# A change to a kernel

A Trainium2 kernel in Tile. Each change is traced through the code before it is run; then its result is given, and at the end why.

## The inputs

From the reference program:

~~~python
D_MODEL = 1024
BATCH = 1
SEQ = 256
DEPTH = 2
GRID_W = 64
CTX_LEN = 256
HEAD_DIM = 64
EPS = 1e-6
NEG = -1e30
N_MOD = 6
SCALE = HEAD_DIM ** -0.5
ROPE_HALF = HEAD_DIM // 2
ROPE_AXIS_FREQS = ROPE_HALF // 2
ROPE_THETA = 10000.0
SWA_Q_HEADS = 8
SWA_KV_HEADS = 2
SWA_GROUP = SWA_Q_HEADS // SWA_KV_HEADS
WINDOW = 128
BLOCK = 128
SWA_WIDTH = SWA_Q_HEADS * HEAD_DIM
SWA_KV_WIDTH = SWA_KV_HEADS * HEAD_DIM
DIFF_HEADS = 4
DIFF_V_DIM = 2 * HEAD_DIM
DIFF_QK_WIDTH = DIFF_HEADS * 2 * HEAD_DIM
DIFF_WIDTH = DIFF_HEADS * DIFF_V_DIM
ATTN_IN = SWA_WIDTH + 2 * SWA_KV_WIDTH + 2 * DIFF_QK_WIDTH + DIFF_WIDTH
POOL_WINDOWS = (2, 4, 8, 16)
POOL_GROUPS = 4
POOL_WIDTH = D_MODEL // 2
POOL_GDIM = POOL_WIDTH // POOL_GROUPS
LRU_WIDTH = D_MODEL // 2
LRU_BLOCKS = 8
LRU_BDIM = LRU_WIDTH // LRU_BLOCKS
CONV_W = 4
CONV_LEFT = CONV_W // 2
LRU_C = 8.0
REC_IN = POOL_WIDTH + 2 * LRU_WIDTH
MIX_WIDTH = SWA_WIDTH + DIFF_WIDTH
PEER_HEADS = 8
PEER_NKEYS = 128
PEER_QDIM = 256
~~~

The reference program's inputs, by name, type and shape:

~~~text
x: float32 [1, 256, 1024]
c: float32 [1, 1024]
ctx: float32 [1, 256, 1024]
c_ctx: float32 [1024]
w_mod: float32 [2, 1024, 6144]
b_mod: float32 [2, 6144]
norm_mix: float32 [2, 1024]
norm_ffn: float32 [2, 1024]
w_out: float32 [2, 1024, 1024]
attn_w_in: float32 [1, 1024, 2304]
swa_sink: float32 [1, 8]
diff_lambda: float32 [1, 4, 64]
diff_subln: float32 [1, 128]
rec_w_in: float32 [1, 1024, 1536]
pool_w: float32 [1, 4, 128, 128]
pool_scale: float32 [1, 512]
lru_conv_w: float32 [1, 4, 512]
lru_conv_b: float32 [1, 512]
lru_wa: float32 [1, 2, 8, 64, 64]
lru_ba: float32 [1, 2, 512]
lru_wx: float32 [1, 2, 8, 64, 64]
lru_bx: float32 [1, 2, 512]
lru_lambda: float32 [1, 2, 512]
peer_wq: float32 [2, 1024, 2048]
peer_subkeys: float32 [2, 8, 2, 128, 128]
peer_u: float32 [2, 16384, 1024]
peer_v: float32 [2, 16384, 1024]
final_norm: float32 [1024]
~~~

## The kernel

This version passes the check below. Parts that the changes do not touch are left out, as marked.

~~~python
import math
from contextlib import ExitStack
import concourse.bass as bass
import concourse.tile as tile
from concourse import mybir
F32 = mybir.dt.float32
F32R = mybir.dt.float32r
BF16 = mybir.dt.bfloat16
F16 = mybir.dt.float16
I32 = mybir.dt.int32
U32 = mybir.dt.uint32
AF = mybir.ActivationFunctionType
OP = mybir.AluOpType
AX = mybir.AxisListType
PSUM = bass.MemoryType.PSUM
DRAM = bass.MemoryType.DRAM
D = 1024
P = 128
C = D // P
LC = 256
LL = 256
T = LC + LL
EPS = 1e-6
HD = 64
SC = HD ** -0.5
LAM0 = 0.8 - 0.6 * math.exp(0.0)
NK = 128
TOPK = 16
HEADS = 8
JB = 8
TG = 16
WSC = 2.0 ** 14
PACE = 1.04
XU = 20
KT = 3
NPQ = 8
NPB = 20
NQL = 3
NBL = 6
LOW = -3.0e38
POOLW = (2, 4, 8, 16)
class Trunk:
    def __init__(self, tc, a):
        self.tc, self.nc, self.a = tc, tc.nc, a
        self.es = ExitStack()
    def pool(self, es, name, bufs=1, space=None, **kw):
        if space is not None:
            kw["space"] = space
        return es.enter_context(self.tc.tile_pool(name=name, bufs=bufs, **kw))
    def setup(self):
# ... lines 51 to 53 left out
        self.hp = self.pool(self.es, "acts")
        self.sm = self.pool(self.es, "small", 2)
        self.dram = self.pool(self.es, "scratch", 1, DRAM)
        self.ct = k.tile([P, C, 2], F32, name="ct")
        nc.sync.dma_start(self.ct, a["ccT"])
        self.XT = k.tile([P, C, T], F32, name="XT")
        nc.scalar.activation(self.ct, self.ct, AF.Silu)
        self.bm = k.tile([P, 2, 48], F32, name="bm")
        nc.gpsimd.dma_start(self.bm, a["bmod"])
        self.nw = k.tile([P, 5, C], F32, name="nw")
        nc.gpsimd.dma_start(self.nw, a["norms"])
        it = k.tile([P, P], F32, name="it")
        nc.gpsimd.iota(it, pattern=[[1, P]], base=0, channel_multiplier=-1,
                       allow_small_or_imprecise_dtypes=True)
        self.ident = k.tile([P, P], F32, name="ident")
        nc.vector.tensor_scalar(self.ident, it, 0.0, None, op0=OP.is_equal)
        self.iota = k.tile([P, P], F32, name="iota")
        nc.gpsimd.iota(self.iota, pattern=[[1, P]], base=0, channel_multiplier=0,
                       allow_small_or_imprecise_dtypes=True)
        self.iota16 = k.tile([P, P], F16, name="iota16")
        nc.vector.tensor_copy(self.iota16, self.iota)
        self.ones1 = k.tile([P, 1], F32, name="ones1")
        nc.vector.memset(self.ones1, 1.0)
        self.mv = [k.tile([P, 48, 2], F32, name=f"mv{l}") for l in range(2)]
    def mod_dots(self, l, n, ss=(0, 1)):
        nc = self.nc
        r = self.mp.tile([P, D], F32, tag="wm", name="wm", bufs=2)
        nc.sync.dma_start(r, self.a["wmodT"][l, n])
        for s in ss:
            j = self.mp.tile([P, D], F32, tag="modjunk", name="mj", bufs=1)
            nc.vector.scalar_tensor_tensor(j, r, 1.0, self.cb[:, s], op0=OP.mult, op1=OP.mult,
                                           accum_out=self.mv[l][:, n, s:s + 1])
    def mod_first(self, ps):
        nc = self.nc
        acc = [ps.tile([P, 2, T], F32, tag="S", name=f"macc{i}") for i in range(2)]
        for c in range(C):
            for x in range(2):
                r = self.w.tile([P, D], F32, tag="raw", name="wm0", bufs=4)
# ... lines 92 to 98 left out
    def mod_pool(self, es, l):
        nc = self.nc
        self.mp = self.pool(es, f"modp{l}", side="right")
        self.cb = self.mp.tile([P, 2, D], F32, name="cb")
        nc.sync.dma_start(self.cb, bass.AP(tensor=self.a["cc"].tensor, offset=self.a["cc"].offset,
                                           ap=[[0, P], [1, 2 * D]]))
        nc.scalar.activation(self.cb, self.cb, AF.Silu)
    def mod_first_fin(self, ps):
        nc, acc = self.nc, self.macc
        row = self.hp.tile([2, 4, T], F32, tag="hl", name="mrow")
        for x in range(2):
            for y in range(2):
                if y:
                    nc.vector.tensor_copy(row[:, x * 2 + y], acc[x][:2, y])
                else:
                    nc.scalar.activation(row[:, x * 2 + y], acc[x][:2, y], AF.Copy)
        pt = ps.tile([P, 16, 2], F32, tag="sm", name="pmt")
        for n in range(16):
            nc.tensor.transpose(pt[:, n], row[:, n // 4, (n % 4) * P:(n % 4 + 1) * P], self.ident[:2, :2])
        nc.vector.tensor_copy(self.mv[0][:, :16], pt)
        for m in range(2):
            self.mod_fin(0, m)
    def mod_fin(self, l, m, ss=(0, 1)):
        nc = self.nc
        v = self.mv[l][:, m * 8:m * 8 + 8, ss[0]:ss[-1] + 1]
        b = self.bm[:, l, m * 8:m * 8 + 8][:, :, None].to_broadcast([P, 8, len(ss)])
        nc.vector.tensor_tensor(v, v, b, op=OP.add)
        if m in (1, 4):
            w = self.nw[:, (l if m == 1 else 2 + l)][:, :, None].to_broadcast([P, 8, len(ss)])
            nc.vector.tensor_scalar(v, v, 1.0, None, op0=OP.add)
            nc.vector.tensor_tensor(v, v, w, op=OP.mult)
    def mvec(self, l, m, c, s):
        return self.mv[l][:, m * 8 + c, s:s + 1]
    def rsqrt(self, y, x):
        V = self.nc.vector
        V.tensor_scalar(y.bitcast(I32), x.bitcast(I32), -0.5, 1597463007.0, op0=OP.mult, op1=OP.add)
        t = self.sm.tile(list(y.shape), F32, tag="rt", name="rt")
        for _ in range(3):
            V.tensor_tensor(t, y, y, op=OP.mult)
            V.scalar_tensor_tensor(t, t, -0.5, x, op0=OP.mult, op1=OP.mult)
            V.scalar_tensor_tensor(y, t, 1.5, y, op0=OP.add, op1=OP.mult)
    def sq_acc(self, tot, c, t0, t1, eng=None):
        nc, n = self.nc, t1 - t0
        sq = tot if c == 0 else self.tp.tile([P, LL], F32, tag="tot", name="sq", bufs=4)[:, :n]
        nc.scalar.activation(sq, self.XT[:, c, t0:t1], AF.Square)
        if c:
            (eng or nc.vector).tensor_tensor(tot, tot, sq, op=OP.add)
    def new_tot(self):
        return self.tp.tile([P, LL], F32, tag="tot", name="tot", bufs=4)
    def norm_rs(self, pq, tot, start=True):
        nc, n = self.nc, tot.shape[-1]
        nt = n // P
        for i in range(nt):
            nc.tensor.matmul(pq[:, i:i + 1], tot[:, i * P:(i + 1) * P], self.ones1, start=start, stop=True,
                             skip_group_check=not start)
        ms = self.sm.tile([P, nt], F32, tag="ms", name="ms")
        nc.vector.tensor_scalar(ms, pq, 1.0 / D, EPS, op0=OP.mult, op1=OP.add)
        rs = self.sm.tile([P, nt], F32, tag="rs", name="rs")
        self.rsqrt(rs, ms)
        return rs
    def norm_rb(self, np_, pb, rs, start=True):
        nc, nt = self.nc, rs.shape[-1]
        for i in range(nt):
            nc.tensor.matmul(pb[:, i * P:(i + 1) * P], rs[:, i:i + 1].to_broadcast([P, P]), self.ident,
                             start=start, stop=True, skip_group_check=not start)
        rb = np_.tile([P, nt * P], F32, tag="rb", name="rb")
        nc.vector.tensor_copy(rb, pb)
        return rb
    def norm_bcast(self, ps, np_, t0, t1, tot=None):
        nc, n = self.nc, t1 - t0
        if tot is None:
            tot = np_.tile([P, n], F32, tag="tot", name="tot")
            for c in range(C):
                sq = tot if c == 0 else np_.tile([P, n], F32, tag="hy", name="sq", bufs=3)
                nc.scalar.activation(sq, self.XT[:, c, t0:t1], AF.Square)
                if c:
                    nc.vector.tensor_tensor(tot, tot, sq, op=OP.add)
        rs = self.norm_rs(ps.tile([P, n // P], F32, tag="sm", name="pq"), tot)
        return self.norm_rb(np_, ps.tile([P, n], F32, tag="mm", name="pb"), rs)
    def h_tiles(self):
        return (self.hp.tile([P, C, T], F32R, tag="hh", name="hh"),
                self.hp.tile([P, C, T], F32R, tag="hl", name="hl"))
    def make_h(self, ps, l, half, t0, t1, out=None, o0=0, mid=None, tot=None):
        nc, n = self.nc, t1 - t0
        with ExitStack() as es:
            np_ = self.pool(es, f"norm{l}{half}{t0}")
            rb = self.norm_bcast(ps, np_, t0, t1, tot)
            if mid:
                mid()
            h = out or self.h_tiles()
            for c in range(C):
                self.h_chunk(np_, l, half, c, h, rb, t0, t1, o0)
        return tuple(x[:, :, o0:o0 + n] for x in h)
    def h_chunk(self, np_, l, half, c, h, rb, t0, t1, o0, dve=(2, 5)):
        nc, n = self.nc, t1 - t0
        hh, hl = (x[:, c, o0:o0 + n] for x in h)
        y = np_.tile([P, n], F32, tag="hy", name="hy", bufs=3)
# ... lines 196 to 201 left out
        if dve:
            nc.vector.tensor_copy(hh, y)
        else:
            nc.scalar.activation(hh, y, AF.Copy)
        (nc.vector if c in dve else nc.gpsimd).tensor_tensor(hl, y, hh.bitcast(F32), op=OP.subtract)
    def split(self, hi, lo, x):
        self.nc.scalar.activation(hi, x, AF.Copy)
        self.nc.vector.tensor_tensor(lo, x, hi.bitcast(F32), op=OP.subtract)
    def load_split(self, src, lo_engine=None, hi_dve=False):
        nc = self.nc
        r = self.w.tile([P, D], F32, tag="raw", name="wr", bufs=4)
        nc.sync.dma_start(r, src)
        hi = self.w.tile([P, D], F32R, tag="whi", name="whi", bufs=3)
        lo = self.w.tile([P, D], F32R, tag="wlo", name="wlo", bufs=3)
        if hi_dve:
            nc.vector.tensor_copy(hi, r)
        else:
            nc.scalar.activation(hi, r, AF.Copy)
        (lo_engine or nc.vector).tensor_tensor(lo, r, hi.bitcast(F32), op=OP.subtract)
        return hi, lo
    def mm3(self, out, w, h, t0, t1, cs=range(C)):
        nc = self.nc
        (whi, wlo), (hh, hl) = w, h
        for c in cs:
            s = slice(c * P, (c + 1) * P)
            nc.tensor.matmul(out, whi[:, s], hh[:, c, t0:t1], start=c == 0, stop=False)
            nc.tensor.matmul(out, whi[:, s], hl[:, c, t0:t1], start=False, stop=False)
            nc.tensor.matmul(out, wlo[:, s], hh[:, c, t0:t1], start=False, stop=c == C - 1)
    def w_out(self, ps, l, mix, t0, t1):
        nc, n = self.nc, t1 - t0
        for d in range(C):
            w = self.load_split(self.a["w_out"][l, d])
            p = ps.tile([P, n], F32, tag="mm", name="po")
            self.mm3(p, w, mix, 0, n)
            for s in range(2):
                u0, u1 = max(t0, s * LC), min(t1, (s + 1) * LC)
                if u0 < u1:
                    x = self.XT[:, d, u0:u1]
                    nc.vector.scalar_tensor_tensor(x, p[:, u0 - t0:u1 - t0], self.mvec(l, 2, d, s), x,
                                                   op0=OP.mult, op1=OP.add)
    def attention(self):
        nc, a = self.nc, self.a
        with ExitStack() as es:
            ps = self.pool(es, "psA", 2, PSUM)
            self.mod_first(ps)
            h = self.make_h(ps, 0, 0, 0, T, mid=lambda: self.mod_first_fin(ps))
            ap = self.pool(es, "attn")
            cos = ap.tile([P, LL], F32, name="cos")
            sin = ap.tile([P, LL], F32, name="sin")
            msk = ap.tile([P, 2, P], BF16, name="msk")
            ib = ap.tile([P, P], BF16, name="ib")
            nc.vector.tensor_copy(ib, self.ident)
            nc.gpsimd.dma_start(cos, a["cos"])
            nc.gpsimd.dma_start(sin, a["sin"])
            nc.gpsimd.dma_start(msk, a["mask"])
            sink = ap.tile([P, 8], F32, name="sink")
            nc.gpsimd.dma_start(sink, bass.AP(tensor=a["sink"].tensor, offset=a["sink"].offset,
                                            ap=[[0, P], [1, 8]]))
            sub = ap.tile([P, P], F32, name="sub")
            nc.gpsimd.dma_start(sub, bass.AP(tensor=a["subln"].tensor, offset=a["subln"].offset,
                                           ap=[[0, P], [1, P]]))
            with ExitStack() as es2:
                wk = self.pool(es2, "projw", 2)
                self.mod_pool(es2, 0)
                lv = self.mp.tile([P, 4, HD], F32, name="lv")
                nc.gpsimd.dma_start(lv, bass.AP(tensor=a["dlam"].tensor, offset=a["dlam"].offset,
                                                ap=[[0, P], [1, 4 * HD]]))
                self.project(ps, ap, wk, h, cos, sin)
                e2 = ap.tile([P, 2], F32, name="e2")
                for i in range(2):
                    j = wk.tile([P, HD], F32, tag="lj", name="lj")
                    nc.vector.scalar_tensor_tensor(j, lv[:, 2 * i], 1.0, lv[:, 2 * i + 1], op0=OP.mult,
                                                           op1=OP.mult, accum_out=e2[:, i:i + 1])
                nc.scalar.activation(e2, e2, AF.Exp)
                nlam = ap.tile([P, 1], F32, name="nlam")
                nc.vector.tensor_tensor(nlam, e2[:, 1:2], e2[:, 0:1], op=OP.subtract)
                nc.vector.tensor_scalar(nlam, nlam, -LAM0, None, op0=OP.add)
                nc.vector.tensor_scalar(sub, sub, 1.0 - LAM0, None, op0=OP.mult)
            for m in range(2, 5):
                self.mod_fin(0, m)
            self.hf = self.h_tiles()
            mix = tuple(x[:, :, LC:] for x in self.hf)
            cst = (sink, msk, ib, sub, nlam)
            wk = self.pool(es, "attw", 2)
            for _ in self.att_seg(ps, wk, 0, mix, cst):
                pass
            self.w_out(ps, 0, mix, 0, LC)
            hc = self.make_h(ps, 0, 1, 0, LC, self.hf)
            f = self.u_fill(ps, hc)
            for _ in self.att_seg(ps, wk, 1, mix, cst):
                next(f, None)
            self.w_out(ps, 0, mix, LC, T)
            for _ in f:
                pass
            self.make_h(ps, 0, 1, LC, T, self.hf, LC)
    def u_step(self, ps, l, j, h, t0, t1, raw=False):
        nc, n = self.nc, t1 - t0
        w = self.load_split(self.a["uT"][l, j], nc.gpsimd, raw)
        p = ps.tile([P, n], F32, tag="mm", name="pu")
        self.mm3(p, w, h, t0, t1)
        g = self.w.tile([P, T], F32, tag="gel", name="gel", bufs=3)[:, :n]
        nc.scalar.activation(g, p, AF.Copy if raw else AF.Gelu)
        nc.scalar.dma_start(self.Gd[l][j][:, t0:t1], g)
    def u_fill(self, ps, h):
        for j in range(XU):
            self.u_step(ps, 0, j, h, 0, LC, True)
            yield
    def project(self, ps, ap, wk, h, cos, sin):
        nc, a = self.nc, self.a
        qk = []
        vt = ap.tile([P, 4, 4, P], F32, name="vt")
        vh = ap.tile([P, 4, 4, HD], F32R, name="vh")
        vl = ap.tile([P, 4, 4, HD], F32R, name="vl")
        for x in (vh, vl):
            nc.gpsimd.memset(x.bitcast(F32), 0.0)
        rest = [(0, n) for n in range(16, 40)]
        for nt in range(18):
            w = self.load_split(a["w_in"][nt], nc.gpsimd)
            p = ps.tile([P, T], F32, tag="mm", name="pp")
            self.mm3(p, w, h, 0, T)
            if nt < 13:
                hi = ap.tile([P, T], F32R, name=f"qh{nt}")
                lo = ap.tile([P, T], F32R, name=f"ql{nt}")
                qk.append((hi, lo))
                self.split(hi[:, :LC], lo[:, :LC], p[:, :LC])
                sw = wk.tile([P, LL], F32, tag="sw", name="sw")
                for b in range(4):
                    nc.scalar.activation(sw[b * 32:(b + 1) * 32],
                                         p[(b ^ 1) * 32:(b ^ 1) * 32 + 32, LC:], AF.Copy)
                nc.vector.tensor_tensor(sw, sw, sin, op=OP.mult)
                o = wk.tile([P, LL], F32, tag="ro", name="ro")
                nc.vector.tensor_tensor(o, p[:, LC:], cos, op=OP.mult)
                nc.vector.tensor_tensor(o, o, sw, op=OP.add)
                nc.vector.tensor_copy(hi[:, LC:], o)
                nc.gpsimd.tensor_tensor(lo[:, LC:], o, hi[:, LC:].bitcast(F32), op=OP.subtract)
            else:
                o = wk.tile([P, T], F32, tag="vT", name="vT")
                nc.scalar.activation(o, p, AF.Copy)
                pt = ps.tile([P, 4, P], F32, tag="sm", name="ptv")
                for b in range(4):
                    nc.tensor.transpose(pt[:, b], o[:, b * P:(b + 1) * P], self.ident)
                if nt == 13:
                    self.split(vh[:, :, 0::3], vl[:, :, 0::3], pt.rearrange("p b (i e) -> p b i e", i=2))
                else:
                    nc.vector.tensor_copy(vt[:, :, nt - 14], pt)
            for _ in range(2):
                if rest:
                    self.mod_dots(*rest.pop(0))
        self.vt, self.vs, self.qk = vt, (vh, vl), qk
    def scores(self, ps, tt, pr, nk, cst):
        nc, qk, swa = self.nc, self.qk, pr < 4
        t = slice(tt * P, (tt + 1) * P)
        (qh, ql), (kh, kl) = (qk[pr], qk[4]) if swa else (qk[pr + 1], qk[pr + 5])
        mask = swa and tt >= 2
        S = ps.tile([P, 2, T], F32, tag="S", name="S")[:, :, :nk]
        for n, (x, y) in enumerate(((qh, kh), (qh, kl), (ql, kh))):
            for i in range(2):
                r = slice(i * HD, i * HD + HD)
                nc.tensor.matmul(S[:, i], x[r, t], y[r, :nk], start=n == 0, stop=n == 2 and not mask)
        if mask:
            mb = 3 if tt == 2 else 2
            for i in range(2):
                nc.tensor.matmul(S[:, i, mb * P:(mb + 1) * P], cst[2], cst[1][:, tt - 2], start=False, stop=True)
        return S
    def softmax(self, wk, S, pr, nk, cst):
        nc, swa = self.nc, pr < 4
        mx = wk.tile([P, 2], F32, tag="mx", name="mx", bufs=4)
        nc.vector.tensor_reduce(mx, S, axis=AX.X, op=OP.max)
        if swa:
            sk = cst[0][:, pr:pr + 5:4]
            nc.vector.scalar_tensor_tensor(mx, mx, SC, sk, op0=OP.mult, op1=OP.max)
            nc.vector.tensor_scalar(mx, mx, -1.0, None, op0=OP.mult)
        else:
            nc.vector.tensor_scalar(mx, mx, -SC, None, op0=OP.mult)
        E = wk.tile([P, 2, T], F32, tag="E", name="E")[:, :, :nk]
        sume = wk.tile([P, 2], F32, tag="sume", name="sume", bufs=4)
        for i in range(2):
            nc.scalar.activation(E[:, i], S[:, i], AF.Exp, bias=mx[:, i:i + 1], scale=SC,
                                 accum_out=sume[:, i:i + 1])
        if swa:
            se = wk.tile([P, 2], F32, tag="se", name="se", bufs=4)
            nc.vector.tensor_tensor(se, sk, mx, op=OP.add)
            nc.scalar.activation(se, se, AF.Exp)
            nc.vector.tensor_tensor(sume, sume, se, op=OP.add)
        nc.vector.reciprocal(sume, sume)
        if not swa:
            nc.vector.tensor_tensor(sume[:, 1:2], sume[:, 1:2], cst[4], op=OP.mult)
        nc.vector.tensor_scalar(E[:, 0], E[:, 0], sume[:, 0:1], None, op0=OP.mult)
        if swa:
            nc.vector.tensor_scalar(E[:, 1], E[:, 1], sume[:, 1:2], None, op0=OP.mult)
        else:
            nc.vector.scalar_tensor_tensor(E[:, 0], E[:, 1], sume[:, 1:2], E[:, 0], op0=OP.mult, op1=OP.add)
        return E
    def att_seg(self, ps, wk, seg, mix, cst):
        nc = self.nc
        mh, ml = mix
        nk = LC * (seg + 1)
        nb = nk // P
        vh, vl = self.vs
        def transp(E, i):
            pt = ps.tile([P, 4, P], F32, tag="sm", name="pt")[:, :nb]
            for b in range(nb):
                nc.tensor.transpose(pt[:, b], E[:, i, b * P:(b + 1) * P], self.ident)
            return pt
        for pr in range(4):
            hi = [wk.tile([P, 4, LC], F32R, tag="PTh", name=f"PTh{i}")[:, :nb] for i in range(2)]
            lo = [wk.tile([P, 4, LC], F32R, tag="PTl", name=f"PTl{i}")[:, :nb] for i in range(2)]
            for x in range(2):
                E = self.softmax(wk, self.scores(ps, seg * 2 + x, pr, nk, cst), pr, nk, cst)
                for i in range(2):
                    to = slice(x * P, (x + 1) * P)
                    self.split(hi[i][:, :, to], lo[i][:, :, to], transp(E, i))
                yield
            po = ps.tile([P, LC], F32, tag="mm", name="poT")
            for i in range(2):
                for b in range(nb):
                    first, last = i + b == 0, i + b == nb
                    x, y = vh[:, b, 2 * i:2 * i + 2], vl[:, b, 2 * i:2 * i + 2]
                    nc.tensor.matmul(po, x, hi[i][:, b], start=first, stop=False)
                    nc.tensor.matmul(po, x, lo[i][:, b], start=False, stop=False)
                    nc.tensor.matmul(po, y, hi[i][:, b], start=False, stop=last)
            self.split(mh[:, pr], ml[:, pr], po)
        dn = [wk.tile([P, 4, P], F32, tag="dn", name=f"dn{x}") for x in range(2)]
        ssq = wk.tile([P, 2, 4], F32, tag="ssq", name="ssq")
        for pr in range(4):
            for x in range(2):
                E = self.softmax(wk, self.scores(ps, seg * 2 + x, pr + 4, nk, cst), pr + 4, nk, cst)
                pt = transp(E, 0)
                PT = wk.tile([P, 4, P], F32, tag="PT", name="PT")[:, :nb]
                nc.scalar.activation(PT, pt, AF.Copy)
                pd = ps.tile([P, P], F32, tag="mm", name="pd")
                for b in range(nb):
                    nc.tensor.matmul(pd, PT[:, b], self.vt[:, b, pr], start=b == 0, stop=b == nb - 1)
                nc.scalar.activation(dn[x][:, pr], pd, AF.Copy)
                sj = wk.tile([P, P], F32, tag="sj", name="sj")
                nc.vector.scalar_tensor_tensor(sj, dn[x][:, pr], 1.0, dn[x][:, pr], op0=OP.mult,
                                               op1=OP.mult, accum_out=ssq[:, x, pr:pr + 1])
                yield
        V = nc.vector
        V.tensor_scalar(ssq, ssq, 1.0 / P, EPS, op0=OP.mult, op1=OP.add)
        rs = wk.tile([P, 2, 4], F32, tag="drs", name="drs")
        self.rsqrt(rs, ssq)
        for x in range(2):
            for i in range(4):
                V.scalar_tensor_tensor(dn[x][:, i], dn[x][:, i], rs[:, x, i:i + 1], cst[3], op0=OP.mult, op1=OP.mult)
            pt = ps.tile([P, 4, P], F32, tag="sm", name="ptd")
            for i in range(4):
                nc.tensor.transpose(pt[:, i], dn[x][:, i], self.ident)
            to = slice(x * P, (x + 1) * P)
            self.split(mh[:, 4:8, to], ml[:, 4:8, to], pt)
    def routing(self, l, ps, rp, qpool, h, n, Wd):
        nc, a = self.nc, self.a
        nt = n // P
        sk = rp.tile([P, 16, NK], F32, name="skey")
        nc.sync.dma_start(sk, a["skeys"][l])
        st = [rp.tile([P, 16, NK], F32, name=f"st{i}") for i in range(nt)]
        for hp in range(16):
            w = self.load_split(a["wq"][l, hp])
            p = ps.tile([P, n], F32, tag="mm", name="pq")
            self.mm3(p, w, h, 0, n)
            qT = rp.tile([P, n], F32, tag="qT", name="qT", bufs=2)
            nc.scalar.activation(qT, p, AF.Copy)
            s = ps.tile([P, nt, NK], F32, tag="sm", name="pscore")
            for i in range(nt):
                nc.tensor.matmul(s[:, i], qT[:, i * P:(i + 1) * P], sk[:, hp], start=True, stop=True)
            for i in range(nt):
                if i % 2:
                    nc.scalar.activation(st[i][:, hp], s[:, i], AF.Copy)
                else:
                    nc.vector.tensor_copy(st[i][:, hp], s[:, i])
        yield
        for i in range(nt):
            yield from self.route_tile(l, ps, rp, st[i], i, Wd)
    def route_tile(self, l, ps, rp, s, it, Wd):
        nc = self.nc
        V = nc.vector
        sv = rp.tile([P, 16, TOPK], F32, tag="sv", name="sv")
        si = rp.tile([P, 16, TOPK], U32, tag="si", name="si")
        for hp in range(16):
# ... lines 481 to 484 left out
            V.max_index(si[:, hp, 8:], sv[:, hp, 8:], s[:, hp])
            yield 1.05
        cand = rp.tile([P, HEADS, TOPK, TOPK], F32, tag="cand", name="cand")
        svp = sv.rearrange("p (h x) k -> p h x k", x=2)
        V.tensor_tensor(cand, svp[:, :, 0, :, None].to_broadcast([P, HEADS, TOPK, TOPK]),
                        svp[:, :, 1, None, :].to_broadcast([P, HEADS, TOPK, TOPK]), op=OP.add)
        yield 2.2
        tv = rp.tile([P, HEADS, TOPK], F32, tag="tv", name="tv")
        ti = rp.tile([P, HEADS, TOPK], U32, tag="ti", name="ti")
        for hh in range(HEADS):
# ... lines 495 to 499 left out
            V.max_index(ti[:, hh, 8:], tv[:, hh, 8:], cd)
            yield 1.7
        sif = rp.tile([P, 16, TOPK], F32, tag="sif", name="sif")
        V.tensor_copy(sif, si)
        sifp = sif.rearrange("p (h x) k -> p h x k", x=2)
        ab = rp.tile([P, 2, HEADS, TOPK], U32, tag="ab", name="ab")
        V.tensor_single_scalar(ab[:, 0], ti, 4, op=OP.logical_shift_right)
        V.tensor_single_scalar(ab[:, 1], ti, 15, op=OP.bitwise_and)
        abf = rp.tile([P, 2, HEADS, TOPK], F32, tag="abf", name="abf")
        V.tensor_copy(abf, ab)
        g = rp.tile([P, 3, HEADS, TOPK], F32, tag="g", name="g")
        for x in range(2):
            eq = rp.tile([P, HEADS, TOPK, TOPK], F32, tag="cand", name="eq")
            V.tensor_tensor(eq.rearrange("p h k j -> p (h k) j"),
                            abf[:, x].rearrange("p h k -> p (h k)")[:, :, None].to_broadcast([P, P, TOPK]),
                            self.iota[:, None, :TOPK].to_broadcast([P, P, TOPK]), op=OP.is_equal)
            yield 2.2
            V.tensor_tensor(eq, eq, sifp[:, :, x, None, :].to_broadcast([P, HEADS, TOPK, TOPK]), op=OP.mult)
            yield 2.2
            V.tensor_reduce(g[:, x], eq, axis=AX.X, op=OP.add)
            yield 2.2
        e = g[:, 2]
        V.tensor_tensor(e, tv, tv[:, :, 0:1].to_broadcast([P, HEADS, TOPK]), op=OP.subtract)
        nc.scalar.activation(e, e, AF.Exp)
        z = rp.tile([P, HEADS], F32, tag="z", name="z")
# ... lines 525 to 528 left out
        pt = ps.tile([P, 3, P], F32, tag="sm", name="ptr")
        for x in range(3):
            nc.tensor.transpose(pt[:, x], g[:, x].rearrange("p h k -> p (h k)"), self.ident)
        gT = rp.tile([P, 4, P], F32, tag="gT", name="gT")
        V.tensor_copy(gT[:, :3], pt)
        c16 = rp.tile([P, P], F16, tag="c16", name="c16")
        V.tensor_copy(c16, gT[:, 2])
        V.tensor_tensor(gT[:, 3], gT[:, 2], c16, op=OP.subtract)
        V.tensor_copy(gT[:, 2], c16)
        yield 2.2
        HB = 4
        lag = []
        def flush(x):
            stg, A, B, u0, t0 = x
            for q0 in range(u0, u0 + HB, 4):
                pw = ps.tile([P, 4, P], F32, tag="pw", name="pw")
                for t in range(q0, q0 + 4):
                    for y in range(2):
                        nc.tensor.matmul(pw[:, t - q0], A[:, t - u0], B[:, y, t - u0], start=y == 0, stop=y == 1)
                nc.scalar.activation(stg[:, :, q0 - t0:q0 - t0 + 4], pw.rearrange("p t j -> p j t"),
                                     AF.Copy, scale=1.0 / WSC)
            if u0 + HB == t0 + TG:
                nc.gpsimd.dma_start(Wd[it * (P // TG) + t0 // TG], stg)
        for t0 in range(0, P, TG):
            stg = rp.tile([P, NK, TG], F32, tag="stg", name="stg", bufs=2)
            for u0 in range(t0, t0 + TG, HB):
                A = rp.tile([P, HB, P], F16, tag="A", name="A", bufs=4)
                B = rp.tile([P, 2, HB, P], F16, tag="B", name="B", bufs=4)
                V.tensor_tensor(A, self.iota[:, None, :].to_broadcast([P, HB, P]),
                                gT[:, 0, u0:u0 + HB, None].to_broadcast([P, HB, P]), op=OP.is_equal)
                for t in range(u0, u0 + HB):
# ... lines 560 to 562 left out
                    if t % 4 == 3:
                        yield 2.3
                lag.append((stg, A, B, u0, t0))
                if len(lag) > 2:
                    flush(lag.pop(0))
        for x in lag:
            yield 0.1
            flush(x)
    def peer(self, l, t0, extra=None):
        nc, a = self.nc, self.a
        n = T - t0
        Wd = self.dram.tile([n // TG, P, NK, TG], F32, name=f"Wd{l}")
        Gd = self.Gd[l]
        with ExitStack() as es:
            ps = self.pool(es, f"psU{l}", 2, PSUM)
            h = self.make_h(ps, l, 1, t0, T, tot=self.tot) if l else self.hf
            rp = self.pool(es, f"route{l}")
            r = self.routing(l, ps, rp, None, h, n, Wd)
            next(r)
            es.enter_context(self.tc.manual_schedule(engines={mybir.EngineType.PE}))
            total = (n // P) * 134.0
            done = 0.0
            pe, pet = 0.0, NK - (XU / 2 if l == 0 else 0)
            for j in range(NK):
                self.u_step(ps, l, j, h, LC if l == 0 and j < XU else 0, n)
                pe += 0.5 if l == 0 and j < XU else 1.0
                while done * pet < total * pe * PACE:
                    c = next(r, None)
                    if c is None:
                        break
                    done += c
            for _ in r:
                pass
        es = ExitStack()
        if l == 0:
            self.rec_consts()
            self.nx = self.pool(self.res, "normx")
        ps = self.pool(es, f"psV{l}", 1, PSUM)
# ... lines 601 to 605 left out
        y = [ps.tile([P, n], F32, name=f"y{d}") for d in range(C)]
        last = []
        for j in range(NK):
            if j % JB == 0:
                wb = vp.tile([P, n // TG, JB, TG], F32, tag="wb", name="wb")
                nc.sync.dma_start(wb, Wd[:, :, j:j + JB, :].rearrange("g i j t -> i g j t"))
            g = vp.tile([P, n], F32, tag="gr", name="gr", bufs=3)
            nc.sync.dma_start(g, Gd[j])
            if l == 0 and j < XU:
                nc.scalar.activation(g[:, :LC], g[:, :LC], AF.Gelu)
            w = self.load_split(a["vT"][l, j])
            G = vp.tile([P, n], F32, tag="G", name="G")
            nc.vector.tensor_tensor(G.rearrange("p (g t) -> p g t", t=TG), wb[:, :, j % JB, :],
                                    g.rearrange("p (g t) -> p g t", t=TG), op=OP.mult)
            gh = vp.tile([P, n], F32R, tag="gh", name="gh", bufs=3)
            gl = vp.tile([P, n], F32R, tag="gl", name="gl", bufs=3)
            self.split(gh, gl, G)
            v = (w, gh, gl)
            if j < NK - KT:
                for d in range(C):
                    self.v_mm(y[d], v, d, 0, n, j == 0)
            else:
                last.append(v)
            if extra:
                next(extra, None)
        if extra:
            for _ in extra:
                pass
        if l == 0:
            self.bridge(es, y, last)
        else:
            self.tot = self.new_tot()
            for d in range(C):
# ... lines 639 to 643 left out
    def v_extra(self, extra, me):
        yield from extra
        me.close()
        self.wx = ExitStack()
        wx = self.pool(self.wx, "wx", side="right")
        self.rec_src()
        for n in range(3):
            self.raw_load(n)
            yield
        for n in range(3):
            self.raw_split(n, self.nc.scalar, self.nc.gpsimd, wx)
            yield
    def v_mm(self, y, v, d, n0, n1, first=False):
        nc = self.nc
        (hi, lo), gh, gl = v
        s = slice(d * P, (d + 1) * P)
        for x, w, g in ((0, hi, gh), (1, hi, gl), (2, lo, gh)):
            nc.tensor.matmul(y[:, n0:n1], w[:, s], g[:, n0:n1], start=first and x == 0, stop=False,
                             skip_group_check=True)
    def v_add(self, l, y, d, s, y0):
        x = self.XT[:, d, s * LC:(s + 1) * LC]
        self.nc.vector.scalar_tensor_tensor(x, y[:, y0:y0 + LC], self.mvec(l, 5, d, s), x, op0=OP.mult, op1=OP.add)
    def bridge(self, es, y, last):
# ... lines 667 to 682 left out
        totl = self.new_tot()
        for k, (v, d) in enumerate(seq):
            if k == NPQ:
                rs = self.norm_rs(pq, tot, False)
# ... lines 687 to 696 left out
    def mod_rest(self):
        for n in range(40, 48):
            self.mod_dots(0, n)
            yield
        self.mod_fin(0, 5)
        for n in range(48):
            self.mod_dots(1, n, (0, 1) if n < 16 else (1,))
            yield
        for m in range(6):
            self.mod_fin(1, m, (0, 1) if m < 2 else (1,))
    def rec_consts(self):
        nc, a, V = self.nc, self.a, self.nc.vector
# ... lines 709 to 711 left out
        for nm, shape, src in (("cw", [P, 4, 5], "conv"), ("gb", [P, 2, 2, 4], "lrub"), ("lam", [P, 8], "lrul"),
                               ("pw", [P, 4, P], "poolw"), ("psc", [P, 4], "pools"), ("rc", [P, 4, LL], "rcnt")):
            k[nm] = rp.tile(shape, F32, name=nm)
            nc.sync.dma_start(k[nm], a[src])
        gh = k["gh"] = rp.tile([P, 2, 2, 4, P], F32R, name="gwh")
        gl = k["gl"] = rp.tile([P, 2, 2, 4, P], F32R, name="gwl")
        for d in range(2):
            for g in range(2):
                gw = self.w.tile([P, 4, P], F32, tag="gel", name="gw", bufs=3)
                nc.sync.dma_start(gw, a["lruw"][:, d, g])
                self.split(gh[:, d, g], gl[:, d, g], gw)
        lam = k["lam"]
        z = rp.tile([P, 8], F32, name="lz")
        nc.scalar.activation(z, lam, AF.Abs)
        nc.scalar.activation(z, z, AF.Exp, scale=-1.0)
        q = rp.tile([P, 8], F32, name="lq")
# ... lines 728 to 731 left out
        s = rp.tile([P, 8], F32, name="ls")
# ... lines 733 to 739 left out
        for nm, m in (("sp", 8.0), ("nsp", -8.0)):
            k[nm] = rp.tile([P, 8], F32, name=nm)
            V.tensor_scalar(k[nm], s, m, None, op0=OP.mult)
    def rec_src(self):
        a, H = self.a, D // 2
        self.src = ([a["rw_in"][n] for n in (4, 5, 6, 7, 0, 1, 2, 3, 8, 9, 10, 11)]
                    + [a["w_out"][1, d, :, x * H:(x + 1) * H] for x in range(2) for d in range(C)])
        self.raws, self.ws = {}, {}
    def recurrent(self, h, tot):
        with ExitStack() as es:
            ps = self.pool(es, "psR", 2, PSUM)
            rp = self.pool(es, "rec")
            wk = self.pool(es, "recw", 2)
            self.rec_body(ps, rp, wk, h, tot)
    def raw_load(self, n):
        src = self.src[n]
        r = self.raws[n] = self.w.tile([P, D], F32, tag="raw", name="wr", bufs=4)[:, :src.shape[-1]]
        self.nc.sync.dma_start(r, src)
    def raw_split(self, n, he, le, pool=None):
        nc, r = self.nc, self.raws.pop(n)
        m = r.shape[-1]
        hi, lo = ((pool or self.w).tile([P, D], F32R, tag=f"w{x}{n if pool else ''}", name=f"w{x}",
                                        bufs=1 if pool else 3)[:, :m] for x in ("hi", "lo"))
        if he is nc.scalar:
            he.activation(hi, r, AF.Copy)
        else:
            he.tensor_copy(hi, r)
        le.tensor_tensor(lo, r, hi.bitcast(F32), op=OP.subtract)
        self.ws[n] = (hi, lo)
    def rec_body(self, ps, rp, wk, h, tot):
        nc, a, k = self.nc, self.a, self.rk
        V, G, A = nc.vector, nc.gpsimd, nc.scalar
        R = rp.tile([P, 2, 4, T], F32, name="R")
        I = rp.tile([P, 2, 4, T], F32, name="I")
        pc, us, uhl, dds = {}, {}, {}, {}
        engines = {**{3: (A, G), 4: (A, V), 5: (A, V), 6: (A, V), 7: (A, V), 8: (V, G), 9: (V, G), 10: (V, G), 11: (V, G)}, **{n: (V, V if n%2 else G) for n in range(20,28)}}
        def nxt(n):
            if n + 3 < len(self.src):
                self.raw_load(n + 3)
            if n < len(self.src):
                self.raw_split(n, *engines.get(n, (V, G)))
        def conv_mm(ii, t0, t1, cs=range(C)):
            for c in cs:
                for i in ii:
                    if i not in pc:
                        pc[i] = ps.tile([P, T], F32, tag=("mm", "mm", "acc2", "acc3")[i], name="pr", bufs=2 - i // 2)
                    self.mm3(pc[i][:, t0:t1], self.ws[i], h, t0, t1, (c,))
        def conv(i):
            p = pc.pop(i)
            del self.ws[i]
            u = us[i] = wk.tile([P, T], F32, tag="u", name="u")
# ... lines 791 to 796 left out
            uh = wk.tile([P, T], F32R, tag="uh", name="uh")
            ul = wk.tile([P, T], F32R, tag="ul", name="ul")
# ... lines 799 to 801 left out
        def gates(i):
            u = us.pop(i)
            uh, ul = uhl.pop(i)
            for gi, o in ((0, R), (1, I)):
                for d in range(2):
                    p = ps.tile([P, T], F32, tag="sm", name="pg")
# ... lines 808 to 816 left out
        def pool(i):
            p = ps.tile([P, LL], F32, tag="mm", name="pr2")
            self.mm3(p, self.ws.pop(4 + i), h, LC, T)
            xp = wk.tile([P, LL + 16], F32, tag="xp", name="xp")
            G.memset(xp[:, :8], 0.0)
            G.memset(xp[:, LL + 8:], 0.0)
            A.activation(xp[:, 8:8 + LL], p, AF.Copy)
            W = POOLW[i]
            src, ln = xp, LL + 16
            x = 1
            while x < W:
                o = wk.tile([P, LL + 16], F32, tag="pl", name="pl", bufs=2)
                ln -= x
                G.tensor_tensor(o[:, :ln], src[:, :ln], src[:, x:x + ln], op=OP.add)
                src, x = o, 2 * x
            dd = dds[i] = wk.tile([P, LL], F32, tag="dd", name="dd")
            G.tensor_tensor(dd, src[:, 8 - W // 2:8 - W // 2 + LL], k["rc"][:, i], op=OP.mult)
            G.tensor_tensor(dd, dd, xp[:, 8:8 + LL], op=OP.subtract)
        def pool_out(i):
            p2 = ps.tile([P, LL], F32, tag="sm", name="pp2")
            nc.tensor.matmul(p2, k["pw"][:, i], dds.pop(i), start=True, stop=True)
            yo = wk.tile([P, LL], F32, tag="yo", name="yo", bufs=1)
            A.activation(yo, p2, AF.Copy, scale=k["psc"][:, i:i + 1])
            A.activation(pm[:, 0, i], yo, AF.Copy)
            V.tensor_tensor(pm[:, 1, i], yo, pm[:, 0, i].bitcast(F32), op=OP.subtract)
        def gate_branch(i):
            p = ps.tile([P, LL], F32, tag="mm", name="pr3")
            self.mm3(p, self.ws.pop(8 + i), h, LC, T)
            A.activation(gg[:, i], p, AF.Gelu)
        def decay(i):
            for d in range(2):
                x = d * 4 + i
                a_ = R[:, d, i]
                A.activation(a_, a_, AF.Exp, scale=k["nsp"][:, x:x + 1])
                a2 = self.w.tile([P, T], F32, tag="gel", name="a2", bufs=3)
                V.tensor_tensor(a2, a_, a_, op=OP.mult)
                V.scalar_tensor_tensor(TH[:, d, i], a2, 1.0, TH[:, d, i], op0=OP.add, op1=OP.mult)
        def root(i):
            for d in range(2):
                A.activation(TH[:, d, i], TH[:, d, i], AF.Sqrt)
        def scan(i):
            for d in range(2):
                V.tensor_tensor(I[:, d, i], I[:, d, i], TH[:, d, i], op=OP.mult)
            V.tensor_tensor_scan(I[:, 0, i], R[:, 0, i], I[:, 0, i], 0.0, op0=OP.mult, op1=OP.add)
            b, a_ = I[:, 1, i], R[:, 1, i]
            V.tensor_tensor_scan(b[:, LC - 1::-1], a_[:, LC - 1::-1], b[:, LC - 1::-1], 0.0, op0=OP.mult, op1=OP.add)
            V.tensor_tensor_scan(b[:, :LC - 1:-1], a_[:, :LC - 1:-1], b[:, :LC - 1:-1], b[:, 0:1],
                                 op0=OP.mult, op1=OP.add)
            V.tensor_tensor(I[:, 0, i, LC:], I[:, 0, i, LC:], I[:, 1, i, LC:], op=OP.add)
        xs = (0, 1, 2)
        conv_mm(xs, 0, LC, range(NQL))
        rs = self.norm_rs(ps.tile([P, LL // P], F32, tag="acc0", name="pq", bufs=1), tot)
        conv_mm(xs, 0, LC, range(NQL, NBL))
        rb = self.norm_rb(self.nx, ps.tile([P, LL], F32, tag="acc1", name="pb", bufs=1), rs)
# ... lines 871 to 881 left out
        TH = rp.tile([P, 2, 4, T], F32, tag="TH", name="TH")
        pm = rp.tile([P, 2, 4, LL], F32R, name="pmix")
        gg = rp.tile([P, 4, LL], F32, name="gg")
# ... lines 885 to 919 left out
        acc = [ps.tile([P, 2, LL], F32, tag=f"acc{i}", name=f"acc{i}", bufs=1) for i in range(4)]
        pmx = (pm[:, 0], pm[:, 1])
        for d in range(C):
            self.w_half(acc, 0, d, pmx)
            nxt(16 + d)
            if d == 2:
                rm = rp.tile([P, 2, 4, LL], F32R, tag="TH", name="rmix")
# ... lines 927 to 937 left out
        self.rs.close()
    def w_half(self, acc, half, d, mix):
        nc = self.nc
        mh, ml = mix
        hi, lo = self.ws.pop(12 + half * C + d)
        o = acc[d % 4][:, d // 4]
        for c in range(4):
            s = slice(c * P, (c + 1) * P)
            first = half == 0 and c == 0 and d < 4
            last = half == 1 and c == 3
            nc.tensor.matmul(o, hi[:, s], mh[:, c], start=first, stop=False, skip_group_check=True)
            nc.tensor.matmul(o, hi[:, s], ml[:, c], start=False, stop=False, skip_group_check=True)
            nc.tensor.matmul(o, lo[:, s], mh[:, c], start=False, stop=last, skip_group_check=True)
    def final(self):
        nc = self.nc
        with ExitStack() as es:
            ps = self.pool(es, "psF", 2, PSUM)
            fp = self.pool(es, "fin", 2)
            pb = self.norm_bcast(ps, fp, LC, T, self.tot)
            for c in range(C):
                o = fp.tile([P, LL], F32, tag="fo", name="fo")
                nc.vector.scalar_tensor_tensor(o, pb, self.nw[:, 4, c:c + 1], self.XT[:, c, LC:],
                                               op0=OP.mult, op1=OP.mult)
                nc.sync.dma_start(self.a["out"][c * P:(c + 1) * P], o)
    def run(self):
        self.setup()
        self.Gd = [self.dram.tile([NK, P, T - l * LC], F32, name=f"Gd{l}") for l in range(2)]
        self.attention()
        self.tp = self.pool(self.es, "tots")
        self.peer(0, 0, self.mod_rest())
        self.wx.close()
        self.res.close()
        self.peer(1, LC)
        self.final()
        self.es.close()
def _layout(i):
# ... lines 974 to 976 left out
    def blocks(w):
        k, n = w.shape[-2:]
        lead = w.shape[:-2]
        w = w.reshape(lead + (k // P, P, n // P, P))
        m = len(lead)
        return w.transpose(tuple(range(m)) + (m + 2, m + 1, m, m + 3)).reshape(lead + (n // P, P, k))
    def chunks(v):
        v = v.reshape(v.shape[:-1] + (v.shape[-1] // P, P))
        return np.moveaxis(v, -1, 0)
# ... lines 986 to 1023 left out
    col = np.tile(np.arange(64), rows).astype(np.float32)
# ... lines 1025 to 1035 left out
def _build(nc, shapes):
    a = {n: nc.dram_tensor(f"in_{n}", s, dt, kind="ExternalInput").ap() for n, (s, dt) in shapes.items()}
    a["out"] = nc.dram_tensor("out_0_dram", (D, LL), F32, kind="ExternalOutput").ap()
    with tile.TileContext(nc) as tc:
        Trunk(tc, a).run()
def kernel(**inputs):
    import numpy as np
    import concourse.bacc as bacc
    from concourse.bass_utils import run_bass_kernel_spmd
    lay = _layout(inputs)
    nc = bacc.Bacc("TRN2", target_bir_lowering=False, num_devices=1)
    _build(nc, {n: (v.shape, mybir.dt.from_np(v.dtype)) for n, v in lay.items()})
    r = run_bass_kernel_spmd(nc, [{f"in_{n}": v for n, v in lay.items()}], core_ids=[0])
    got = np.asarray(r.results[0]["out_0_dram"])
    return np.ascontiguousarray(got.T).reshape(1, LL, D)
~~~

## The check

Each version is built for the chip and then run in the instruction-level simulator with its race detector on. The run must end, and the outputs must be finite and agree with the reference within bounds. A version can fail by a data race, a semaphore race, a deadlock, NaN or inf, wrong values, a read of memory that it has not written, or a refusal by the build. The simulator fills memory that was never written with NaN and refuses most reads of bytes that still belong to an earlier tile. Tile gives a tile its slot at its first write; tiles of one tag take their slots in the order in which the code first writes them, while other ready work may be reordered; a deadlock over slots is found when the kernel is built.

## Change 1, to the kernel above

~~~diff
--- before.py
+++ after.py
@@ -239,6 +239,7 @@
                     x = self.XT[:, d, u0:u1]
                     nc.vector.scalar_tensor_tensor(x, p[:, u0 - t0:u1 - t0], self.mvec(l, 2, d, s), x,
                                                    op0=OP.mult, op1=OP.add)
+            yield
     def attention(self):
         nc, a = self.nc, self.a
         with ExitStack() as es:
@@ -266,7 +267,9 @@
                 lv = self.mp.tile([P, 4, HD], F32, name="lv")
                 nc.gpsimd.dma_start(lv, bass.AP(tensor=a["dlam"].tensor, offset=a["dlam"].offset,
                                                 ap=[[0, P], [1, 4 * HD]]))
-                self.project(ps, ap, wk, h, cos, sin)
+                wc = self.pool(es2, "attc", 2)
+                oc = [self.w.tile([P, 2, LC], F32, tag="gel", name="oc", bufs=3) for _ in range(2)]
+                self.project(ps, ap, wk, h, cos, sin, lambda: self.att_swa(ps, wc, 0, oc, (sink, msk, ib)))
                 e2 = ap.tile([P, 2], F32, name="e2")
                 for i in range(2):
                     j = wk.tile([P, HD], F32, tag="lj", name="lj")
@@ -280,20 +283,24 @@
             for m in range(2, 5):
                 self.mod_fin(0, m)
             self.hf = self.h_tiles()
-            mix = tuple(x[:, :, LC:] for x in self.hf)
+            mixc, mixl = (tuple(x[:, :, t:t + LC] for x in self.hf) for t in (0, LC))
             cst = (sink, msk, ib, sub, nlam)
             wk = self.pool(es, "attw", 2)
-            for _ in self.att_seg(ps, wk, 0, mix, cst):
-                pass
-            self.w_out(ps, 0, mix, 0, LC)
+            for i in range(2):
+                self.split(mixc[0][:, 2 * i:2 * i + 2], mixc[1][:, 2 * i:2 * i + 2], oc[i])
+            self.weave(self.att_swa(ps, wk, 1, mixl, cst), self.att_diff(ps, wk, 0, mixc, cst))
+            dl = self.att_diff(ps, wk, 1, mixl, cst)
+            self.weave(self.w_out(ps, 0, mixc, 0, LC), dl)
             hc = self.make_h(ps, 0, 1, 0, LC, self.hf)
             f = self.u_fill(ps, hc)
-            for _ in self.att_seg(ps, wk, 1, mix, cst):
-                next(f, None)
-            self.w_out(ps, 0, mix, LC, T)
+            self.weave(dl, f)
+            self.weave(self.w_out(ps, 0, mixl, LC, T), f)
             for _ in f:
                 pass
             self.make_h(ps, 0, 1, LC, T, self.hf, LC)
+    def weave(self, first, second):
+        for _ in first:
+            next(second, None)
     def u_step(self, ps, l, j, h, t0, t1, raw=False):
         nc, n = self.nc, t1 - t0
         w = self.load_split(self.a["uT"][l, j], nc.gpsimd, raw)
@@ -306,23 +313,25 @@
         for j in range(XU):
             self.u_step(ps, 0, j, h, 0, LC, True)
             yield
-    def project(self, ps, ap, wk, h, cos, sin):
+    def project(self, ps, ap, wk, h, cos, sin, fill):
         nc, a = self.nc, self.a
-        qk = []
+        qk = self.qk = {}
         vt = ap.tile([P, 4, 4, P], F32, name="vt")
         vh = ap.tile([P, 4, 4, HD], F32R, name="vh")
         vl = ap.tile([P, 4, 4, HD], F32R, name="vl")
         for x in (vh, vl):
             nc.gpsimd.memset(x.bitcast(F32), 0.0)
         rest = [(0, n) for n in range(16, 40)]
-        for nt in range(18):
+        self.vt, self.vs = vt, (vh, vl)
+        f = None
+        for k, nt in enumerate((0, 1, 2, 3, 4, 13, 5, 9, 14, 6, 10, 15, 7, 11, 16, 8, 12, 17)):
             w = self.load_split(a["w_in"][nt], nc.gpsimd)
             p = ps.tile([P, T], F32, tag="mm", name="pp")
             self.mm3(p, w, h, 0, T)
             if nt < 13:
                 hi = ap.tile([P, T], F32R, name=f"qh{nt}")
                 lo = ap.tile([P, T], F32R, name=f"ql{nt}")
-                qk.append((hi, lo))
+                qk[nt] = hi, lo
                 self.split(hi[:, :LC], lo[:, :LC], p[:, :LC])
                 sw = wk.tile([P, LL], F32, tag="sw", name="sw")
                 for b in range(4):
@@ -335,7 +344,7 @@
                 nc.vector.tensor_copy(hi[:, LC:], o)
                 nc.gpsimd.tensor_tensor(lo[:, LC:], o, hi[:, LC:].bitcast(F32), op=OP.subtract)
             else:
-                o = wk.tile([P, T], F32, tag="vT", name="vT")
+                o = self.w.tile([P, T], F32, tag="gel", name="vT", bufs=3)
                 nc.scalar.activation(o, p, AF.Copy)
                 pt = ps.tile([P, 4, P], F32, tag="sm", name="ptv")
                 for b in range(4):
@@ -347,7 +356,12 @@
             for _ in range(2):
                 if rest:
                     self.mod_dots(*rest.pop(0))
-        self.vt, self.vs, self.qk = vt, (vh, vl), qk
+            if k == 6:
+                f = fill()
+            if f and k % 3:
+                next(f, None)
+        for _ in f:
+            pass
     def scores(self, ps, tt, pr, nk, cst):
         nc, qk, swa = self.nc, self.qk, pr < 4
         t = slice(tt * P, (tt + 1) * P)
@@ -373,7 +387,7 @@
             nc.vector.tensor_scalar(mx, mx, -1.0, None, op0=OP.mult)
         else:
             nc.vector.tensor_scalar(mx, mx, -SC, None, op0=OP.mult)
-        E = wk.tile([P, 2, T], F32, tag="E", name="E")[:, :, :nk]
+        E = wk.tile([P, 2, nk if swa else T], F32, tag="E", name="E")[:, :, :nk]
         sume = wk.tile([P, 2], F32, tag="sume", name="sume", bufs=4)
         for i in range(2):
             nc.scalar.activation(E[:, i], S[:, i], AF.Exp, bias=mx[:, i:i + 1], scale=SC,
@@ -392,25 +406,24 @@
         else:
             nc.vector.scalar_tensor_tensor(E[:, 0], E[:, 1], sume[:, 1:2], E[:, 0], op0=OP.mult, op1=OP.add)
         return E
-    def att_seg(self, ps, wk, seg, mix, cst):
-        nc = self.nc
-        mh, ml = mix
+    def transp(self, ps, E, i, nb):
+        pt = ps.tile([P, 4, P], F32, tag="sm", name="pt")[:, :nb]
+        for b in range(nb):
+            self.nc.tensor.transpose(pt[:, b], E[:, i, b * P:(b + 1) * P], self.ident)
+        return pt
+    def att_swa(self, ps, wk, seg, mix, cst):
+        nc = self.nc
         nk = LC * (seg + 1)
         nb = nk // P
         vh, vl = self.vs
-        def transp(E, i):
-            pt = ps.tile([P, 4, P], F32, tag="sm", name="pt")[:, :nb]
-            for b in range(nb):
-                nc.tensor.transpose(pt[:, b], E[:, i, b * P:(b + 1) * P], self.ident)
-            return pt
         for pr in range(4):
-            hi = [wk.tile([P, 4, LC], F32R, tag="PTh", name=f"PTh{i}")[:, :nb] for i in range(2)]
-            lo = [wk.tile([P, 4, LC], F32R, tag="PTl", name=f"PTl{i}")[:, :nb] for i in range(2)]
+            hi = [wk.tile([P, nb, LC], F32R, tag="PTh", name=f"PTh{i}") for i in range(2)]
+            lo = [wk.tile([P, nb, LC], F32R, tag="PTl", name=f"PTl{i}") for i in range(2)]
             for x in range(2):
                 E = self.softmax(wk, self.scores(ps, seg * 2 + x, pr, nk, cst), pr, nk, cst)
                 for i in range(2):
                     to = slice(x * P, (x + 1) * P)
-                    self.split(hi[i][:, :, to], lo[i][:, :, to], transp(E, i))
+                    self.split(hi[i][:, :, to], lo[i][:, :, to], self.transp(ps, E, i, nb))
                 yield
             po = ps.tile([P, LC], F32, tag="mm", name="poT")
             for i in range(2):
@@ -420,13 +433,21 @@
                     nc.tensor.matmul(po, x, hi[i][:, b], start=first, stop=False)
                     nc.tensor.matmul(po, x, lo[i][:, b], start=False, stop=False)
                     nc.tensor.matmul(po, y, hi[i][:, b], start=False, stop=last)
-            self.split(mh[:, pr], ml[:, pr], po)
+            if seg:
+                self.split(mix[0][:, pr], mix[1][:, pr], po)
+            else:
+                nc.scalar.activation(mix[pr // 2][:, pr % 2], po, AF.Copy)
+    def att_diff(self, ps, wk, seg, mix, cst):
+        nc = self.nc
+        mh, ml = mix
+        nk = LC * (seg + 1)
+        nb = nk // P
         dn = [wk.tile([P, 4, P], F32, tag="dn", name=f"dn{x}") for x in range(2)]
         ssq = wk.tile([P, 2, 4], F32, tag="ssq", name="ssq")
         for pr in range(4):
             for x in range(2):
                 E = self.softmax(wk, self.scores(ps, seg * 2 + x, pr + 4, nk, cst), pr + 4, nk, cst)
-                pt = transp(E, 0)
+                pt = self.transp(ps, E, 0, nb)
                 PT = wk.tile([P, 4, P], F32, tag="PT", name="PT")[:, :nb]
                 nc.scalar.activation(PT, pt, AF.Copy)
                 pd = ps.tile([P, P], F32, tag="mm", name="pd")
~~~

### Trace

1. The hunks in order.
 - `w_out` gains a `yield` after each `d`, so it becomes a generator.
 - `attention` adds pool `attc` and two `oc` tiles on tag `gel` of `self.w`, passes a filler to `project`, cuts `self.hf` into `mixc` (columns 0:256) and `mixl` (256:512), splits `oc` into `mixc` chunks 0..3, and drives the rest through `weave`.
 - `weave` is new; `u_step` and `u_fill` are unchanged.
 - `project` turns `qk` into a dict, reorders `nt`, moves `vT` to tag `gel`, and steps the filler.
 - `softmax` sizes `E` by `nk` for the windowed heads.
 - `att_seg` becomes `transp`, `att_swa` and `att_diff`; the PTh and PTl tiles get `nb` blocks, and segment 0 writes `po` into `oc`.

2. Is every `w_out` call iterated? The two printed calls are both first arguments of `weave`, whose `for` exhausts them. Each yields 8 times, once per `d` in `range(C)`. No call is left as an idle generator in the printed lines.

3. Are the filler's inputs there in `project`? The order is 0,1,2,3,4,13,5,... At k=5, nt=13 writes `vh` and `vl`; by k=4 the keys 0..4 exist in `qk`. `f = fill()` happens at k=6, where `k % 3` is 0, so nothing runs. The trips are k=7,8,10,11,13,14,16,17, which is eight `next` calls. `att_swa` yields 4 x 2 = 8 times, so after k=17 it is paused at its eighth yield. `for _ in f: pass` then resumes it, and the last `po` for `pr`=3 is written to `oc[1][:, 1]`. All four quarter writes (`mix[pr // 2][:, pr % 2]`) are complete. `self.vs` is set before the loop, and `cst` of three entries suffices because segment 0 uses only `cst[0]`; `mask` is false for tt 0 and 1.

4. Can the three `gel` slots deadlock? First writes go vT at k=5, vT at k=8, `oc[0]` at the third `next` (k=10, ending pr=0), vT at k=11, vT at k=14, `oc[1]` at the seventh `next` (k=16), vT at k=17. Each vT is freed by its transposes into `sm`, which wait on nothing later. With both `oc` tiles held, one slot remains for the last vT, and it is enough. `oc` is read by the two splits before `u_fill` first asks for `gel`. Sizes are 2 x 256 x 4 = 2048 bytes, the same as [P,512] F32. No cycle.

5. Does the space in `project` fit? The bytes per partition are: `w` 16384+12288+12288+6144 = 47104; `acts` 32768; constants about 19584; `small` 192; `attn` 73056. That gives 172704. `projw` without vT is 2048+2048+512 = 4608. `modp` is 8192+4096+8192+1024 = 21504. `attc` is PTh 4096, PTl 4096, E 4096 and three small tags of 128, or 12672. The sum is 211488, against about 208 KiB = 212992 usable on the Trainium skill's SBUF page. The `attw` phase with the norm pool is 172704 + 34304 + 5120 = 212128 both before and after, so the new peak is below one that already fits. Pools opened in the unseen lines of `setup` count equally in both phases. Space does not refuse it.

6. Are operands legal? `nc.scalar.activation(mix[pr // 2][:, pr % 2], po, AF.Copy)` reads PSUM and writes SBUF F32 on ScalarE. The splits of `oc` are SBUF to SBUF, shape [P,2,256] on both sides. PTh becoming [P,nb,LC] leaves the same view shapes. PSUM tags and tile sizes are unchanged. Nothing here is refused.

7. Does `weave(self.att_swa(ps, wk, 1, mixl, cst), self.att_diff(ps, wk, 0, mixc, cst))` finish both? The code is `for _ in first: next(second, None)`. `att_swa` yields eight times (pr 0..3, x 0..1), so `att_diff` gets eight `next` calls.
 - First call: it allocates `dn` and `ssq`, does pr=0, x=0, and stops at yield 1.
 - Fourth call: it does pr=1, x=1, and stops at yield 4.
 - Eighth call: it does pr=3, x=1, and stops at yield 8, inside the loop.
 Then `first` runs its last `po` split and ends; the `for` ends with it. `weave` has no loop over `second`, and this generator is an unnamed argument, so nothing can resume it.

8. What stands after yield 8 in `att_diff`? The `ssq` scaling, `self.rsqrt(rs, ssq)`, the scaling of `dn`, the transposes into `ptd`, and `self.split(mh[:, 4:8, to], ml[:, 4:8, to], pt)`. That split is the only writer of chunks 4..7 of `mixc`. For segment 0 it is never emitted. In the old code, `for _ in self.att_seg(...): pass` ran the generator to its end.

9. Is there another writer of those bytes before the read? `self.hf` is a fresh pair from `h_tiles`, on single-buffer tags `hh` and `hl`. Before `w_out`, columns 0:256 get only chunks 0..3 from the `oc` splits; `att_swa` segment 1 writes columns 256:512, chunks 0..3. Next, `self.weave(self.w_out(ps, 0, mixc, 0, LC), dl)` calls `mm3` with `cs=range(C)`, so c=4 reads `hh[:, 4, 0:256]`, unwritten in this tile. The slot last held the `h` of `project`, so the bytes belong to an earlier tile. `make_h` for columns 0:256 writes them only later.

10. Does the same defect hit `dl`? It receives eight `next` calls during `w_out`, stopping at yield 8. `self.weave(dl, f)` has `dl` first, so the `for` resumes it, runs the tail and ends with no call on `f`. `mixl` chunks 4..7 are then written before the second `w_out`. `f` is stepped eight times by that `w_out` and drained by `for _ in f`. This segment is complete; only context segment 0 is cut short.

11. Weighing: the slot use, space and filler order close. The missing tail of segment 0 is certain on every schedule, being decided by Python's iteration counts. The first effect expected is the first `w_out` matmul at chunk 4 reading parts of `self.hf` that no instruction wrote and that still hold the earlier `h`. The check refuses such a read, ahead of any comparison of values.

Verdict before the run: it reads memory that it has not written, or goes out of bounds (chance of passing: 3 in 100).

### Result

The version read memory that it had not written, or went out of bounds.

~~~text
RuntimeError: Attempt to read data for sbuf tensor hh_1614 (id: 304) accessed memory that's potentially conflicting with
  - hh_243 (line 179, 
~~~

## Trying a fix

Steps 7 to 9 found it: `hh_1614` is the pair made for `self.hf`, and `hh_243` (line 179, where the message is cut) the earlier tile of that tag. The repair can resume context `att_diff` after `weave`; draining inside `weave` would also drain `dl` and `f` early.

~~~diff
--- before.py
+++ after.py
@@ -289,5 +289,8 @@
             for i in range(2):
                 self.split(mixc[0][:, 2 * i:2 * i + 2], mixc[1][:, 2 * i:2 * i + 2], oc[i])
-            self.weave(self.att_swa(ps, wk, 1, mixl, cst), self.att_diff(ps, wk, 0, mixc, cst))
+            dc = self.att_diff(ps, wk, 0, mixc, cst)
+            self.weave(self.att_swa(ps, wk, 1, mixl, cst), dc)
+            for _ in dc:
+                pass
             dl = self.att_diff(ps, wk, 1, mixl, cst)
             self.weave(self.w_out(ps, 0, mixc, 0, LC), dl)
~~~

`for _ in dc` resumes the generator after its eighth yield, so `mixc` chunks 4..7 are written before the first `w_out` reads them. No tag or pool is added. The two `dn` slots are freed by the context tail before `dl` first writes its pair. `dl` is finished by the later `weave`, and `f` by its own loop. The remaining risk is a second fault in the woven part, which the simulator had not reached. Chance of passing: 90 in 100.

The patched version passed the check.

The run confirms that emitting the context tail before `w_out` clears the refused read, and that no second fault lay behind it in the simulator; a chip was not tried. The patch cures the fault and keeps the interleaving up to the eighth yield. No other printed `weave` call needs mending.

## Why change 1 failed

The rule is the check's: the simulator refuses most reads of bytes that still belong to an earlier tile, and the `w_out` matmul's read of `hh` is one of them. Before the change, `for _ in self.att_seg(ps, wk, 0, mix, cst)` ran to the end, so the tail was emitted ahead of `w_out`. On a chip the harm would be real by the code: no instruction writes chunks 4 to 7 before the matmuls, which would multiply stale or other leftover data (not run).

The trace in hindsight. Steps 7 to 9 decided it, and they hold. Recounting gives the same figures: 172704, 211488 and 212128 bytes, filler steps at k=7, 8, 10, 11, 13, 14, 16, 17, and `oc` first writes at k=10 and k=16. The patched version leaves the `gel` order, the `attc` pool and the handling of `dl` as they were, so its pass settles the slot and space doubts of steps 4 and 5 and the resumption in step 10 for the simulator.

To carry over. When straight code becomes generators stepped in pairs, count the yields of each against the `next` calls it gets, and check that something runs each one to its end before any of its remaining work is needed.
